# A change to a kernel

A Trainium2 kernel in raw Bass. Each change is traced through the code before it is run; then its result is given, and at the end why.

## The inputs

From the reference program:

~~~python
D_MODEL = 1024
BATCH = 1
SEQ = 1024
DEPTH = 1
ATT_HEADS = 8
HEAD_DIM = 64
D_ATT = ATT_HEADS * HEAD_DIM
Q_BLOCK = 128
ATT_SCALE = HEAD_DIM ** -0.5
FORGET_BIAS_MEAN = 2.0
D_CONV = 256
CONV_WIDTH = 31
POOL_WINDOWS = (2, 4, 8, 16)
N_POOL = len(POOL_WINDOWS)
POOL_GROUP = 64
D_POOL = N_POOL * POOL_GROUP
D_MIX = D_ATT + D_CONV + D_POOL
D_IN = 3 * D_ATT + ATT_HEADS + 2 * D_CONV + D_POOL
D_FF = 2816
FFN_CONV_WIDTH = 3
EPS = 1e-6
NEG = -1e30
DEPTH_2 = 2
CHUNK = 64
N_A_LAYERS = DEPTH_2 // 2
N_B_LAYERS = DEPTH_2 - N_A_LAYERS
RET_HEADS = 8
RET_QK_DIM = D_MODEL // RET_HEADS
RET_V_DIM = 2 * RET_QK_DIM
RET_QK_WIDTH = RET_HEADS * RET_QK_DIM
RET_WIDTH = RET_HEADS * RET_V_DIM
RET_IN_WIDTH = 2 * RET_QK_WIDTH + 2 * RET_WIDTH
DIFF_HEADS = 8
DIFF_HEAD_DIM = D_MODEL // (2 * DIFF_HEADS)
DIFF_V_DIM = 2 * DIFF_HEAD_DIM
DIFF_QK_WIDTH = DIFF_HEADS * 2 * DIFF_HEAD_DIM
DIFF_WIDTH = DIFF_HEADS * DIFF_V_DIM
DIFF_IN_WIDTH = DIFF_QK_WIDTH + DIFF_WIDTH
def setup_inputs(seed=0):
    out = dict(first_inputs(seed))
    for name, value in second_inputs(seed + 1).items():
        if name != "x":
            out[name + "_2"] = value
    return out
def setup_inputs(seed=0):
    import zlib
    import numpy as np
    out = dict(_drawn_inputs(seed))
    spreads = {}
    factors = {'q_norm_g': 7.245,
     'k_norm_g': 6.254,
     'conv_ln_g': 4.063,
     'conv_ln_b': 3.712,
     'post_norm_2': 2.973,
     'kv_norm_2': 3.611,
     'lam_q2_2': 24.224,
     'lam_k2_2': 200.0,
     'sub_norm_b_2': 105.061,
     'lam_k1_2': 3.436}
    for name, (base, spread) in spreads.items():
        noise = np.random.default_rng([zlib.crc32(name.encode()), seed]).standard_normal(out[name].shape)
        drawn = base * np.exp(spread * noise) if base else spread * noise
        out[name] = __import__('jax').numpy.asarray(drawn.astype(out[name].dtype))
    for name, factor in factors.items():
        out[name] = (out[name] * factor).astype(out[name].dtype)
    return out
~~~

## The kernel

This version passes the check below. Parts that the changes do not touch are left out, as marked.

~~~python
from contextlib import ExitStack
import math
import numpy as np
import concourse.bass as bass
from concourse import mybir
from concourse.alu_op_type import AluOpType as ALU
F32 = mybir.dt.float32
F32R = mybir.dt.float32r
BF16 = mybir.dt.bfloat16
ACT = mybir.ActivationFunctionType
AX = mybir.AxisListType.X
P = 128
S = 1024
D = 1024
KT = D // P
NB = S // P
HALF = 512
EPS = 1e-6
NEG = -1e30
ATT_PAIRS = 4
CONV_W = 31
PAD = 32
FF_TILES = 22
RET_HEADS = 8
DIFF_HEADS = 8
LAMBDA_INIT = 0.8 - 0.6 * math.exp(-0.3 * 1)
UNIT = 2048
LN_EXP = "natural_log_exp_and_others"
# ... lines 29 to 45 left out
U_ATT = 4
U_WO = U_ATT + 2 * ATT_PAIRS
U_FFN = U_WO + 4
FF_GROUPS = FF_TILES // 2
FF_LOOPS = (FF_GROUPS - 1) // 2
U_RET = U_FFN + 3 * FF_GROUPS
# ... lines 52 to 58 stand in the diff
        base0 = nc.sbuf_base
# ... lines 60 to 62 left out
        def at(name, shape, dt, off):
# ... lines 64 to 66 left out
        K = 1024
        A = at("A", [P, KT, S], F32, 0)
        HH = at("HH", [P, KT, S], F32R, 32 * K)
        HL = at("HL", [P, KT, S], F32R, 64 * K)
# ... lines 71 to 73 left out
        xr7 = at("xr7", [P, S], F32, 108 * K)
        WH = [at(f"WH{n}", [P, UNIT], F32R, (112 + 8 * n) * K) for n in range(2)]
        WL = [at(f"WL{n}", [P, UNIT], F32R, (128 + 8 * n) * K) for n in range(2)]
# ... lines 77 to 88 left out
        ones = small_at("ones", [P, P], F32)
        small = small_at("small", [P, 16, 8], F32)
        tinyp = small_at("tinyp", [P, 8], F32)
        carry = small_at("carry", [P, 16], F32)
        epsc = small_at("epsc", [P, 1], F32)
# ... lines 94 to 96 left out
        def work(name, shape, dt, off):
            return at(name, shape, dt, W0 + off)
        def ps(name, cols):
            return ctx.enter_context(nc.psum_tensor(name, [P, cols], F32))
        PB = [ps("PB0", 1024), ps("PB1", 1024)]
        TBB, OBB = ps("TBB", 1024), ps("OBB", 1024)
        TB = [TBB[:, 0:HALF], TBB[:, HALF:1024]]
        OB = [OBB[:, 0:HALF], OBB[:, HALF:1024]]
        def sem(name):
            return ctx.enter_context(nc.semaphore(name))
        pe_done, act_done, dve_done = sem("pe_done"), sem("act_done"), sem("dve_done")
# ... lines 108 to 112 left out
        unit_begun = sem("unit_begun")
        loaded = sem("loaded")
        x_in = [sem(f"x_in{n}") for n in range(4)]
        tabs = sem("tabs")
        spilled = sem("spilled")
        reloaded = sem("reloaded")
        x_again = [sem(f"x_again{n}") for n in range(4)]
        stored = sem("stored")
        conv_taps = sem("conv_taps")
        pooled = sem("pooled")
        swapped = sem("swapped")
        swapped_first = [sem(f"swapped_first{n}") for n in range(4)]
        cleared = sem("cleared")
# ... lines 126 to 128 left out
        def p_(name, n=0, m=None):
            a, k = PAR[name]
            return par[:, a + n:a + n + (k - n if m is None else m)]
# ... lines 132 to 136 left out
            def start(self, phase, after=None):
                self.close()
                self.phase, self.base, self.names, self.iters = phase, self.total, {}, 1
                self.tiles_of = after
                if after:
                    return
                ends = [counts.get(other, {}).get(phase, (1,))[0] for other in ("pe", "act", "dve")]
                if ends[0]:
                    self.e.wait_ge(pe_done, ends[0])
                if ends[1]:
                    self.e.wait_ge(act_done, ends[1])
                if ends[2]:
                    self.e.wait_ge(dve_done, ends[2])
# ... lines 150 to 155 left out
            def mark(self, name):
                assert name not in self.names, name
                self.names[name] = len(self.names) + 1
                return 1
        def at_mark(x, other, name, i=None):
            got = counts.get(other, {}).get(x.phase)
            if got is None:
                return 1
            base, per, names = got
            return base + names[name] if i is None else i * per + (base + names[name])
        def done_in(other, phase, name):
            got = counts.get(other, {}).get(phase)
            return got[0] + got[2][name] if got else 1
# ... lines 169 to 178 left out
        def mm3(pe, out, wh, wl, xh, xl, start, stop):
            first = pe.e.matmul(out, wh, xh, start=start, stop=False)
            pe.e.matmul(out, wh, xl, start=False, stop=False)
            return pe.e.matmul(out, wl, xh, start=False, stop=stop), first
        def unit(pe, n, i=None, per=0):
            pe.e.wait_ge(unit_split, n + 1 if i is None else i * per + (n + 1))
            pe.fresh = True
            return n % 2
        def low_part(dve, n, i=None, per=0):
            s = n % 2
            full = 16 * (n // 2 + 1) if i is None else i * (8 * per) + 16 * (n // 2 + 1)
            dve.e.wait_ge(raw_full[s], full)
            dve.e.wait_ge(hi_full[s], full)
            dve.e.tensor_tensor(WL[s][:, :], RAW[:, :], WH[s][:, :].bitcast(F32),
                                ALU.subtract).then_inc(unit_split, 1)
# ... lines 194 to 212 left out
        def dense_unit(pe, outs, slot, xh, xl, names, order=range(KT), each=None, begun=False):
            order = list(order)
            for k in order:
                if pe.tiles_of:
                    pe.e.wait_ge(dve_done, tile_ready(pe, k))
                for tile in range(2):
                    for h in range(2):
                        c = tile * 1024 + k * P
                        last, first = mm3(pe, outs[tile][:, h * HALF:(h + 1) * HALF],
# ... lines 222 to 225 left out
                        if pe.fresh:
                            first.then_inc(unit_begun, 1)
                            pe.fresh = False
                        if k == order[-1] and names[tile][h]:
                            last.then_inc(pe_done, pe.mark(names[tile][h]))
# ... lines 231 to 236 stand in the diff
                            skip_group_check=True)
        def halves(pe, out, w, x, name, start=True, stop=True):
            for h in range(2):
                mm = pe.e.matmul(out[:, h * HALF:(h + 1) * HALF], w, x[:, h * HALF:(h + 1) * HALF],
# ... lines 241 to 243 left out
        sqn = work("sqn", [P, 4, S], F32, 0)
        sq8 = work("sq8", [P, KT, S], F32, 0)
        rbn = work("rbn", [P, S], F32, 16 * K)
        tmn = work("tmn", [P, 2, S], F32, 20 * K)
        def norm_pe(pe, ph, squares="own"):
# ... lines 249 to 292 left out
        def norm_act(act, ph, squares="own"):
# ... lines 294 to 300 left out
        def norm_dve(dve, ph, gain, squares="own", lows=()):
            dve.start(ph)
            pairs_dve(dve, squares, lows)
            def low(k):
                dve.e.wait_ge(act_done, at_mark(dve, "act", f"hi{k}"))
                dve.e.tensor_tensor(HL[:, k, :], tmn[:, k % 2, :], HH[:, k, :].bitcast(F32),
                                             ALU.subtract).then_inc(dve_done, dve.mark(f"lo{k}"))
# ... lines 308 to 330 left out
        def total_pe(pe, ph, before, buf, bank):
            pe.start(ph, before)
            warm(pe, bank, 3)
            pe.e.wait_ge(dve_done, done_in("dve", before, f"acc{KT - 1}"))
            halves(pe, TBB, ones[:, :], buf[:, 0, :], "total")
# ... lines 336 to 343 left out
        def total_act(act, ph, out):
            act.start(ph)
            act.e.preload_act_table_set(LN_EXP)
            act.e.wait_ge(pe_done, at_mark(act, "pe", "total"))
            roots(act, TBB, out)
        def xs_pieces():
            return [io["xs"].rearrange("(k p) s -> p k s", p=P)[:, 2 * n:2 * n + 2, :] for n in range(4)]
# ... lines 351 to 361 left out
        def post_dve(dve, ph, gain, xr_of, split):
            dve.start(ph)
            dve.e.wait_ge(act_done, at_mark(dve, "act", "root"))
            def low(k):
                dve.e.wait_ge(act_done, at_mark(dve, "act", f"hi{k}"))
                dve.e.tensor_tensor(HL[:, k, :], A[:, k, :], HH[:, k, :].bitcast(F32),
                                    ALU.subtract).then_inc(dve_done, dve.mark(f"lo{k}"))
            for k in range(KT):
# ... lines 370 to 373 left out
                if k % 2 == 0:
                    dve.e.wait_ge(x_again[k // 2], 16 if split else (48 if k == 6 else 32))
                dve.e.wait_ge(dve_done, at_mark(dve, "dve", f"t{k}"))
                dve.e.tensor_tensor(A[:, k, :], tmn[:, k % 2, :], xr_of(k), ALU.add).then_inc(dve_done, dve.mark(f"add{k}"))
                if split and k:
# ... lines 379 to 390 stand in the diff
        def spill(act):
            act.e.dma_start(io["xs"].rearrange("(k p) s -> p k s", p=P), A[:, :, :]).then_inc(spilled, 16)
# ... lines 393 to 400 left out
        def out_pe(pe, ph, u0, after, order):
            pe.start(ph, after)
            dense_unit(pe, PB, u0 % 2, HH, HL, ((None, "d0"), (None, "d1")), order, None, True)
            for m in range(2, KT):
                if m % 2 == 0:
                    slot = unit(pe, u0 + m // 2)
                if m >= 2:
                    pe.e.wait_ge(dve_done, at_mark(pe, "dve", f"y{m - 2}"))
                dense(pe, PB[m % 2], slot, m % 2, HH, HL, f"d{m}")
        def out_act(act, ph, add):
            act.start(ph)
            if add:
                act.e.dma_start(A[:, 2:KT, :], io["xT"].rearrange("(k p) s -> p k s", p=P)[:, 2:KT, :]).then_inc(
                    reloaded, 16)
            else:
                act.e.wait_ge(spilled, 16 + 64)
                for n in range(3):
                    act.e.dma_start(XRB[:, 2 * n:2 * n + 2, :], xs_pieces()[n]).then_inc(x_again[n], 16)
                act.e.dma_start(XRB[:, 6, :], xs_pieces()[3][:, 0, :]).then_inc(x_again[3], 16)
                act.e.dma_start(xr7[:, :], xs_pieces()[3][:, 1, :]).then_inc(x_again[3], 16)
            for k in range(KT):
                square_act(act, k, lambda k: f"y{k}")
        def out_dve(dve, ph, u0, add, nth=0):
# ... lines 424 to 589 left out
        DB, AO = OB[1], OB[0]
# ... lines 591 to 604 left out
        ot = work("ot", [P, NB, P], F32, 40 * K)
# ... lines 606 to 612 left out
        sg = work("sg", [P, S], F32, 36 * K)
# ... lines 614 to 616 left out
        DIFF_PLAN = [[("g", 0, 0, 4)], [("g", 0, 4, 8)], [("g", 1, 0, 8)], [("q", 0, 0, 8)], [("q", 1, 0, 8)],
                     [("k", 0, 0, 8)], [("k", 1, 0, 8)], [("v", 0, 0, 8)], [("v", 1, 0, 2)], [("v", 1, 2, 8)]]
# ... lines 619 to 623 left out
        def transposes(pe, dst, src, blocks, name):
            for c, b in enumerate(blocks):
                mm = pe.e.transpose(dst[:, c * P:(c + 1) * P], src(b), c_("ident"))
            mm.then_inc(pe_done, pe.mark(name))
        def project(pe, part, i, u0, ahead, freed, bank=DB, begun=False):
# ... lines 629 to 635 left out
            for k in range(k0, k1):
# ... lines 637 to 639 left out
                mm, first = mm3(pe, bank[:, :], WH[n % 2][:, c:c + P], WL[n % 2][:, c:c + P],
# ... lines 641 to 645 left out
            pe.tiles_of = None
            if k1 == KT:
                mm.then_inc(pe_done, pe.mark(f"D{x}{h}"))
        def square_sums(pe, x, h, i):
# ... lines 650 to 656 stand in the diff
                if t:
                    for c in range(2):
                        pe.e.wait_ge(act_done, at_mark(pe, "act", f"e{c}_{t - 1}", i))
                for b in range(0, n if not forget else 0, HALF):
                    w = max(256, min(HALF, n - b))
                    for q_part, k_part in ((qh, kh), (qh, kl), (ql, kh)):
                        for c in range(2):
                            rows = slice(64 * c, 64 * c + 64)
# ... lines 665 to 684 left out
                                    pe_done, pe.mark(f"s{c}_{t}"))
# ... lines 686 to 694 stand in the diff
                    pe.e.wait_ge(act_done, at_mark(pe, "act", f"e{c}_{t}", i))
# ... lines 696 to 754 left out
            for g in range(2):
                transposes(pe, TB[g], lambda b: vF[:, b * P:(b + 1) * P], range(4 * g, 4 * g + 4), f"vt{g}")
# ... lines 757 to 765 stand in the diff
                    pe.e.wait_ge(act_done, at_mark(pe, "act", "vt1", i))
# ... lines 767 to 773 left out
                if forget:
# ... lines 775 to 787 stand in the diff
        def norm_half_act(act, x, h, i, bank=DB):
            e, cols = act.e, slice(h * HALF, (h + 1) * HALF)
            act.e.wait_ge(pe_done, at_mark(act, "pe", f"D{x}{h}", i))
            e.activation((qN if x == "q" else kN)[:, cols], bank[:, :], ACT.Copy).then_inc(
# ... lines 792 to 809 left out
        def rope_half_act(act, x, h, i, bank=DB, first=False):
            act.e.wait_ge(pe_done, at_mark(act, "pe", f"D{x}{h}", i))
            act.e.activation(rope_buffers(x, h, i, first)[0], bank[:, :], ACT.Copy).then_inc(act_done, act.mark(f"raw{x}{h}"))
        def rope_half_dve(dve, x, h, i, first=False):
# ... lines 814 to 824 left out
            e.tensor_tensor(dst[:, cols], dst[:, cols], turned, ALU.add).then_inc(dve_done, dve.mark(f"{x}{h}T"))
        def value_half_act(act, h, i, bank=DB):
# ... lines 827 to 833 stand in the diff
                n = (t + 1) * P
                e.wait_ge(dve_done, at_mark(act, "dve", f"m{c}_{t}", i))
                e.activation((E0, E1)[c][:, 0:n], PB[c][:, 0:n], ACT.Exp, bias=small[:, c, t:t + 1],
# ... lines 837 to 858 left out
            def row_out(t):
                e.wait_ge(pe_done, at_mark(act, "pe", f"pv{t}", i))
                if forget:
                    e.activation(oT[:, t * P:(t + 1) * P], AO[:, 0:P], ACT.Copy).then_inc(act_done, act.mark(f"o{t}"))
                else:
                    e.wait_ge(dve_done, at_mark(act, "dve", f"r{t}", i))
                    e.activation(ot[:, t, :], AO[:, 0:P], ACT.Copy, scale=small[:, 6, t:t + 1]).then_inc(
                        act_done, act.mark(f"o{t}"))
            for t in range(NB):
# ... lines 868 to 874 left out
                if not forget and more and t == NB - 1:
                    e.wait_ge(dve_done, at_mark(act, "dve", "q1T", i))
                    e.activation(qh[:, :], qN[:, :], ACT.Copy, scale=0.125).then_inc(act_done, act.mark("cq"))
# ... lines 878 to 885 stand in the diff
                for k in early[t] if t < len(early) else ():
# ... lines 887 to 905 stand in the diff
                e.preload_act_table_set(LN_EXP)
            if more and forget:
# ... lines 908 to 920 stand in the diff
                e.tensor_reduce(small[:, c, t:t + 1], PB[c][:, 0:(t + 1) * P], AX, ALU.max,
# ... lines 922 to 965 left out
# ... lines 966 to 971 stand in the diff
# ... lines 972 to 981 left out
                for k in early[t] if t < len(early) else ():
                    low_tile(dve, k)
# ... lines 984 to 989 stand in the diff
                part_dve(dve, NB)
            if more:
# ... lines 992 to 995 left out
        def low_scores(dve, i):
# ... lines 997 to 1000 left out
            dve.e.tensor_tensor(kl[:, :], kN[:, :], kh[:, :].bitcast(F32),
                                ALU.subtract).then_inc(dve_done, dve.mark("kl"))
# ... lines 1003 to 1026 stand in the diff
                                  HH[:, k, half], HL[:, k, half], k == ks[0], k == ks[-1])
                if pe.fresh:
                    first.then_inc(unit_begun, 1)
                    pe.fresh = False
            last.then_inc(pe_done, pe.mark(f"part{t}"))
        def whole_pe(pe, n, k, start):
            pe.e.wait_ge(dve_done, at_mark(pe, "dve", f"lo{k}"))
            for m in range(2):
                c = m * 1024 + k * P
                for h in range(2):
# ... lines 1037 to 1051 stand in the diff
            dve.e.tensor_tensor(A[:, m, half], A[:, m, half], DB[:, :], ALU.add).then_inc(
                dve_done, dve.mark(f"part{t}"))
# ... lines 1054 to 1123 left out
            def root(n):
                x, h = FIRST[n]
                e.wait_ge(pe_done, at_mark(act, "pe", f"n{x}{h}"))
                if n >= 2:
                    e.wait_ge(dve_done, at_mark(act, "dve", f"N{FIRST[n - 2][0]}{FIRST[n - 2][1]}"))
                e.activation(rbf[n % 2][:, :], (DB, AO)[n % 2][:, :], ACT.Ln, bias=epsc[:, 0:1]).then_inc(
                    act_done, act.mark(f"r{x}{h}"))
                e.wait_ge(act_done, at_mark(act, "act", f"r{x}{h}"))
                e.activation(rbf[n % 2][:, :], rbf[n % 2][:, :], ACT.Exp, scale=-0.5).then_inc(
                    act_done, act.mark(f"rr{x}{h}"))
# ... lines 1134 to 1246 left out
        CONV_OUT = [OBB, TBB]
# ... lines 1248 to 1354 left out
        def ffn_pe(pe, ph, steps, u0, n=None):
# ... lines 1356 to 1396 left out
        def ffn_act(act, ph, steps, u0, j0, n=None):
# ... lines 1398 to 1446 left out
        def ffn_dve(dve, ph, steps, u0, j0, n=None):
# ... lines 1448 to 1537 left out
        SM = work("SM", [P, NB, P], F32, 8 * K)
# ... lines 1539 to 1543 left out
        on = work("on", [P, NB, 256], F32, 16 * K)
# ... lines 1545 to 1808 left out
        def lam_end_dve(dve):
            e = dve.e
            dve.e.wait_ge(act_done, at_mark(dve, "act", "exp"))
# ... lines 1812 to 1817 stand in the diff
            pe.iters = DIFF_HEADS - 1
# ... lines 1819 to 1825 stand in the diff
                def block_out(t):
                    e.wait_ge(act_done, at_mark(act, "act", f"o{t}", i))
                    if t:
# ... lines 1829 to 1849 stand in the diff
            with e.Fori(0, DIFF_HEADS - 1) as i:
# ... lines 1851 to 1853 left out
# ... lines 1854 to 1860 stand in the diff
                e.wait_ge(spilled, 16 + 64)
                e.wait_ge(act_done, at_mark(dve, "act", "silu", i))
                for g in range(2):
                    e.wait_ge(pe_done, at_mark(dve, "pe", f"ot{g}", i))
                    e.scalar_tensor_tensor(
# ... lines 1866 to 1878 stand in the diff
            with e.Fori(0, DIFF_HEADS - 1) as i:
# ... lines 1880 to 1885 left out
        def _(sp):
# ... lines 1887 to 1920 left out
            with sp.Fori(0, DIFF_HEADS - 2) as i:
                gained(U_DIFF + 3, i)
                swaps(i)
                gained(U_DIFF + 4, i)
            gained(U_DIFF + 3, DIFF_HEADS - 2)
# ... lines 1926 to 1931 stand in the diff
                if n >= 2:
                    pool.wait_ge(unit_begun, m * 2 + n)
                pool.dma_start(WH[n % 2][:, :], source.rearrange("u p n -> p (u n)")).then_inc(hi_full[n % 2], 16)
# ... lines 1935 to 1991 left out
        def _(e):
# ... lines 1993 to 2002 left out
            if STOP > 5:
                total_pe(pe, "norm_a", "ffn_last", sqn, PB[0])
                ret_pe(pe, "ret")
                total_pe(pe, "post_a", "ret_last", sqr, PB[0])
                warm(pe, OBB, 3)
                pe.e.wait_ge(act_done, at_mark(pe, "act", "root"))
# ... lines 2009 to 2016 stand in the diff
        def _(e):
            act = Engine(e, "act")
            e.dma_start(par[:, :], io["par"]).then_inc(loaded, 16)
# ... lines 2020 to 2029 left out
            if STOP > 5:
                norm_a_act(act, "norm_a")
                ret_act(act, "ret")
# ... lines 2033 to 2042 stand in the diff
            dve = Engine(e, "dve")
            dve.start("set")
            e.memset(ones[:, :], 1.0).then_inc(dve_done, dve.mark("ones"))
# ... lines 2046 to 2054 left out
            if STOP > 5:
                ret_tabs_dve(dve, "norm_a")
                ret_dve(dve, "ret")
# ... lines 2058 to 2065 stand in the diff
def constants():
# ... lines 2067 to 2089 left out
    for half in (64, 32):
# ... lines 2091 to 2097 left out
def lay_out(x):
# ... lines 2099 to 2109 left out
    put("post_b", tiles(x["post_norm_2"][1]))
# ... lines 2111 to 2122 left out
    units = np.zeros((NU, P, UNIT), np.float32)
    def cols(w, a, n=P):
# ... lines 2125 to 2151 left out
        units[n] = rows(x["w_down"][0], g * 256, 256)
# ... lines 2153 to 2155 left out
    for h in range(RET_HEADS):
        n = U_RET + 4 * h
        two(n, cols(w, h * P), cols(w, 1024 + h * P))
# ... lines 2159 to 2164 stand in the diff
        two(n + 1, cols(x["w_in_b_2"][0], 1024 + h * P), cols(x["w_kv_2"], 1024 + h * P))
    return par, units
def program(new, arrays, stop=None):
    counts = {}
    for _ in range(2):
        nc = new("TRN2", target_bir_lowering=False, num_devices=1)
        io = {n: nc.dram_tensor(n, a.shape, F32, kind="ExternalInput").ap() for n, a in arrays.items()}
        io["out"] = nc.dram_tensor("out", (D, S), F32, kind="ExternalOutput").ap()
        io["xs"] = nc.dram_tensor("xs", (D, S), F32, kind="Internal").ap()
        io["gu"] = nc.dram_tensor("gu", (2 * DIFF_HEADS, P, UNIT), F32, kind="Internal").ap()
# ... lines 2175 to 2181 left out
    par, units = lay_out(x)
# ... lines 2183 to 2187 left out
~~~

## The check

Each version is built for the chip and then run in the instruction-level simulator with its race detector on. The run must end, and the outputs must be finite and agree with the reference within bounds. A version can fail by a data race, a semaphore race, a deadlock, NaN or inf, wrong values, a read of memory that it has not written, or a refusal by the build. The simulator fills memory that was never written with NaN and refuses most reads of bytes that still belong to an earlier tile.

## Change 1, to the kernel above

~~~diff
--- before.py
+++ after.py
@@ -52,7 +52,7 @@
 U_DIFF = U_RET + 4 * RET_HEADS
 U_WOB = U_DIFF + 2 * DIFF_HEADS
 U_WOA = U_RET + 4 * (RET_HEADS - 1)
-NU = U_WOB + 4
+NU = U_WOB + 6
 def build(nc, io, counts, stop=None):
     made = {"pe": {}, "act": {}, "dve": {}}
     with ExitStack() as ctx:
@@ -231,6 +231,8 @@
                 if each:
                     each(k)
             pe.tiles_of = None
+        def cols_of(h):
+            return slice(h * HALF, (h + 1) * HALF)
         def warm(pe, bank, n, cols=HALF):
             for _ in range(n):
                 pe.e.matmul(bank[:, 0:cols], c_("ident"), con[:, 0:cols], start=True, stop=True,
@@ -379,12 +381,6 @@
                     low(k - 1)
             if split:
                 low(KT - 1)
-        def post_b_act(act, ph):
-            total_act(act, ph, rbn)
-            for n in range(4):
-                act.e.wait_ge(dve_done, at_mark(act, "dve", f"add{2 * n + 1}"))
-                act.e.dma_start(io["out"].rearrange("(k p) s -> p k s", p=P)[:, 2 * n:2 * n + 2, :],
-                                A[:, 2 * n:2 * n + 2, :]).then_inc(stored, 16)
         XRB = work("XRB", [P, 7, S], F32, 28 * K)
         def xr_last(k):
             return xr7[:, :] if k == KT - 1 else XRB[:, k, :]
@@ -650,7 +646,7 @@
             pe.e.wait_ge(act_done, at_mark(pe, "act", f"raw{x}{h}", i))
             pe.e.matmul(DB[:, :], c_("blk"), sqh[:, :], start=True, stop=True).then_inc(
                 pe_done, pe.mark(f"n{x}{h}"))
-        def attend_pe(pe, i, forget, plan, u0, more, fill=None):
+        def attend_pe(pe, i, forget, plan, u0, more, fill=None, late=None):
             last_evac = [None]
             def scores(t):
                 n = (t + 1) * P
@@ -686,9 +682,7 @@
             def turn_bank(t, c, g):
                 return TB[c if forget and t < 4 else g]
             def turn(t, c):
-                if not more and not forget and not c and t in PART_ROWS[False]:
-                    part_pe(pe, t, False)
-                elif not more and t and not c and not (forget and t in PART_ROWS[True]):
+                if not more and t and not c and not (forget and t in PART_ROWS[True]) and not (late and t > 5):
                     warm(pe, TB[0], 1 if forget else 2)
                 src = (E0, E1)[c]
                 if forget:
@@ -757,9 +751,13 @@
             for t in range(NB):
                 projections(t)
                 if forget and not more and t in PART_ROWS[True]:
-                    part_pe(pe, t, True)
+                    part_pe(pe, t)
+                if late:
+                    late(t, 0)
                 if t:
                     values(t - 1)
+                if late:
+                    late(t, 1)
                 if fill:
                     fill(t)
                 if t == 0:
@@ -775,13 +773,15 @@
                     turn(t, 1)
             projections(NB)
             if forget and not more:
-                part_pe(pe, NB, True)
+                part_pe(pe, NB)
+            if late:
+                late(NB, 0)
             values(NB - 1)
+            if late:
+                late(NB, 1)
+                return
             if not forget:
                 projections(NB + 1)
-            if not more and not forget:
-                for k in (4, 5):
-                    whole_pe(pe, U_WOB, k, k == 4)
             pe.e.wait_ge(dve_done, at_mark(pe, "dve", f"r{NB - 1}b" if forget else "on", i))
             for g in range(2):
                 transposes(pe, TB[g], lambda b: ot[:, b, :], range(4 * g, 4 * g + 4), f"ot{g}")
@@ -827,7 +827,7 @@
             act.e.wait_ge(pe_done, at_mark(act, "pe", f"Dv{h}", i))
             act.e.activation(vF[:, h * HALF:(h + 1) * HALF], bank[:, :], ACT.Copy).then_inc(
                 act_done, act.mark(f"rawv{h}"))
-        def attend_act(act, i, forget, plan, more, block_out=None, early=(), fill=None):
+        def attend_act(act, i, forget, plan, more, block_out=None, early=(), fill=None, late=None):
             e = act.e
             busy = [None]
             def exps(t, c):
@@ -878,8 +878,14 @@
                     e.wait_ge(dve_done, at_mark(act, "dve", "k1T", i))
                     e.activation(kh[:, :], kN[:, :], ACT.Copy).then_inc(act_done, act.mark("ck"))
                 halves_out(t)
-                if t and more and True:
+                if late:
+                    late(t, 0)
+                if t and (more or late):
                     row_out(t - 1)
+                if t and late:
+                    block_out(t - 1)
+                if late:
+                    late(t, 1)
                 root_of(t)
                 if fill:
                     fill(t)
@@ -887,19 +893,21 @@
                     if not forget and k == 0:
                         e.wait_ge(pe_done, at_mark(act, "pe", "Dg1", i))
                     high_tile(act, k)
-                if not more and not forget and t in PART_ROWS[False]:
-                    part_act(act, t)
                 if not more and forget and t == 4:
                     reload_act(act)
                 if t + 1 < NB:
                     exps(t + 1, 0)
                     exps(t + 1, 1)
-                if not (more and True):
+                if not (more or late):
                     row_out(t)
-                    if block_out and t + 1 < NB:
-                        block_out(t)
-                elif block_out and t:
+                elif block_out and t and not late:
                     block_out(t - 1)
+            if late:
+                late(NB, 0)
+                row_out(NB - 1)
+                block_out(NB - 1)
+                late(NB, 1)
+                return
             if not forget:
                 e.wait_ge(dve_done, at_mark(act, "dve", "rawg1", i))
                 e.activation(sg[:, :], sg[:, :], ACT.Silu).then_inc(act_done, act.mark("silu"))
@@ -908,13 +916,12 @@
                 e.wait_ge(dve_done, at_mark(act, "dve", "Nq1", i))
                 e.activation(qT[:, :], qN[:, :], ACT.Copy, scale=0.125).then_inc(act_done, act.mark("cq"))
             if block_out:
-                if more:
-                    row_out(NB - 1)
+                row_out(NB - 1)
                 block_out(NB - 1)
             halves_out(NB if forget else NB + 1)
             if forget and more:
                 row_out(NB - 1)
-        def attend_dve(dve, i, forget, plan, u0, more, early=(), fill=None):
+        def attend_dve(dve, i, forget, plan, u0, more, early=(), fill=None, late=None):
             e = dve.e
             def maximum(t, c):
                 e.wait_ge(pe_done, at_mark(dve, "pe", f"s{c}_{t}", i))
@@ -966,6 +973,8 @@
             for t in range(NB):
                 if forget and not more and t in PART_ROWS[True]:
                     part_dve(dve, t)
+                if late:
+                    late(t, 0)
                 out_of_banks(t, 0)
                 if not forget:
                     gates(t)
@@ -984,6 +993,8 @@
                 if t + 1 < NB:
                     weights(t + 1)
                 halves_in(t)
+                if late:
+                    late(t, 1)
                 if more and t == 4:
                     low_part(dve, u0 + 3, i, 2)
             if forget and not more:
@@ -1003,24 +1014,19 @@
         HEADS = {True: ATT_PAIRS, False: DIFF_HEADS}
         MIX_EARLY = ((6,), (7,), (0,), (1,), (2,))
         DIFF_EARLY = ((), (), (0, 1), (2, 3), (4, 5), (6,))
-        PARTS = {True: (U_WO, (6, 7, 0, 1)), False: (U_WOB, (0, 1, 2, 3))}
-        PART_ROWS = {True: (5, 6, 7, 8), False: (4, 5, 6, 7)}
-        def part_of(t, forget):
-            n = PART_ROWS[forget].index(t)
-            return n // 2, slice(n % 2 * HALF, (n % 2 + 1) * HALF)
-        def part_pe(pe, t, forget):
-            (n, ks), (m, half) = PARTS[forget], part_of(t, forget)
-            if t == PART_ROWS[forget][0]:
+        PART_TILES = (6, 7, 0, 1)
+        PART_ROWS = {True: (5, 6, 7, 8), False: ()}
+        def part_of(t):
+            n = PART_ROWS[True].index(t)
+            return n // 2, cols_of(n % 2)
+        def part_pe(pe, t):
+            (n, ks), (m, half) = (U_WO, PART_TILES), part_of(t)
+            if t == PART_ROWS[True][0]:
                 unit(pe, n)
                 pe.e.wait_ge(dve_done, at_mark(pe, "dve", f"lo{ks[-1]}"))
-                if forget:
-                    pe.e.wait_ge(act_done, at_mark(pe, "act", "crt1"))
-                else:
-                    pe.e.wait_ge(dve_done, at_mark(pe, "dve", "rawg1"))
-            elif forget:
+                pe.e.wait_ge(act_done, at_mark(pe, "act", "crt1"))
+            else:
                 pe.e.wait_ge(dve_done, at_mark(pe, "dve", f"part{t - 1}"))
-            else:
-                pe.e.wait_ge(act_done, at_mark(pe, "act", f"part{t - 1}"))
             for k in ks:
                 c = m * 1024 + k * P
                 last, first = mm3(pe, DB[:, :], WH[n % 2][:, c:c + P], WL[n % 2][:, c:c + P],
@@ -1037,15 +1043,11 @@
                     half = slice(h * HALF, (h + 1) * HALF)
                     mm3(pe, PB[m][:, half], WH[n % 2][:, c:c + P], WL[n % 2][:, c:c + P],
                         HH[:, k, half], HL[:, k, half], start, False)
-        def part_act(act, t):
-            m, half = part_of(t, False)
-            act.e.wait_ge(pe_done, at_mark(act, "pe", f"part{t}"))
-            act.e.activation(A[:, m, half], DB[:, :], ACT.Copy).then_inc(act_done, act.mark(f"part{t}"))
         def reload_act(act):
             act.e.wait_ge(dve_done, at_mark(act, "dve", "lo1"))
             act.e.dma_start(A[:, 0:2, :], io["xT"].rearrange("(k p) s -> p k s", p=P)[:, 0:2, :]).then_inc(reloaded, 16)
         def part_dve(dve, t):
-            m, half = part_of(t, True)
+            m, half = part_of(t)
             dve.e.wait_ge(pe_done, at_mark(dve, "pe", f"part{t}"))
             if t == PART_ROWS[True][0]:
                 dve.e.wait_ge(reloaded, 16)
@@ -1812,6 +1814,203 @@
             e.tensor_tensor(tinyp[:, 4:5], tinyp[:, 7:8], tinyp[:, 6:7], ALU.subtract).then_inc(dve_done, dve.mark("l0"))
             dve.e.wait_ge(dve_done, at_mark(dve, "dve", "l0"))
             e.tensor_scalar(tinyp[:, 4:5], tinyp[:, 4:5], LAMBDA_INIT, None, ALU.subtract).then_inc(dve_done, dve.mark("neg_lam"))
+        LAST_ROWS = {6: (0, 1), 7: (2, 3), 8: (4, 5)}
+        LAST_ORDER = (4, 5, 6, 7, 0, 1, 2, 3)
+        LAST_UNITS = (U_WOB + 2, U_WOB + 3, U_WOB + 4, U_WOB + 5)
+        LAST_BANKS = [PB[1][:, cols_of(0)], PB[1][:, cols_of(1)], TB[1], DB, AO, PB[0][:, cols_of(0)],
+                      PB[0][:, cols_of(1)], PB[1][:, cols_of(0)]]
+        at7 = work("at7", [P, S], F32, 48 * K)
+        sqe = [work("sqe0", [P, 4, HALF], F32, 8 * K), work("sqe1", [P, 4, HALF], F32, 0)]
+        def early_bank(m):
+            return DB if m < 6 else PB[0][:, cols_of(m - 6)]
+        def out_half_pe(pe, bank, n, m, h, name):
+            for k in range(KT):
+                c = m % 2 * 1024 + k * P
+                mm, first = mm3(pe, bank, WH[n % 2][:, c:c + P], WL[n % 2][:, c:c + P], HH[:, k, cols_of(h)],
+                                HL[:, k, cols_of(h)], k == 0, k == KT - 1)
+                if pe.fresh:
+                    first.then_inc(unit_begun, 1)
+                    pe.fresh = False
+            mm.then_inc(pe_done, pe.mark(name))
+        def early_out_pe(pe, m):
+            if m % 2 == 0:
+                unit(pe, U_WOB + m // 2)
+            if m == 6:
+                pe.fresh = False
+            if m == 0:
+                pe.e.wait_ge(dve_done, at_mark(pe, "dve", "lo7_0"))
+            elif m < 6:
+                pe.e.wait_ge(act_done, at_mark(pe, "act", f"f{m - 1}"))
+            out_half_pe(pe, early_bank(m), U_WOB + m // 2, m, 0, f"f{m}")
+        def last_pe(pe, t, place):
+            if t == 5 and place == 0:
+                pe.e.wait_ge(dve_done, at_mark(pe, "dve", "on0"))
+                transposes(pe, DB, lambda b: ot[:, b, :], range(4), "ot0")
+            if t in LAST_ROWS:
+                early_out_pe(pe, LAST_ROWS[t][place])
+            if t == NB and place == 1:
+                pe.e.wait_ge(dve_done, at_mark(pe, "dve", "on1"))
+                transposes(pe, TB[0], lambda b: ot[:, b, :], range(4, NB), "ot1")
+                for m in (6, 7):
+                    early_out_pe(pe, m)
+        def last_square_act(act, j, m, h):
+            if j >= 4:
+                act.e.wait_ge(dve_done, at_mark(act, "dve", f"acc{j - 3}_{h}"))
+            act.e.wait_ge(act_done, at_mark(act, "act", f"f{m}" if h == 0 else f"y{m}"))
+            act.e.activation(sqe[h][:, 1 + (j - 1) % 3 if j else 0, :], A[:, m, cols_of(h)], ACT.Square).then_inc(
+                act_done, act.mark(f"sq{j}_{h}"))
+        def last_sum_dve(dve, j, h):
+            dve.e.wait_ge(act_done, at_mark(dve, "act", f"sq{j}_{h}"))
+            if j > 1:
+                dve.e.wait_ge(dve_done, at_mark(dve, "dve", f"acc{j - 1}_{h}"))
+            dve.e.tensor_tensor(sqe[h][:, 0, :], sqe[h][:, 0, :], sqe[h][:, 1 + (j - 1) % 3, :], ALU.add).then_inc(
+                dve_done, dve.mark(f"acc{j}_{h}"))
+        def last_act(act, t, place):
+            e = act.e
+            def out(m):
+                e.wait_ge(pe_done, at_mark(act, "pe", f"f{m}"))
+                e.activation(A[:, m, cols_of(0)], early_bank(m), ACT.Copy).then_inc(act_done, act.mark(f"f{m}"))
+            def high(h):
+                e.wait_ge(dve_done, at_mark(act, "dve", f"at{h}"))
+                e.activation(HH[:, KT - 1, cols_of(h)], at7[:, cols_of(h)], ACT.Copy).then_inc(
+                    act_done, act.mark(f"hi7_{h}"))
+            if t == 3 and place == 0:
+                e.wait_ge(dve_done, at_mark(act, "dve", "rawg1"))
+                e.activation(sg[:, :], sg[:, :], ACT.Silu).then_inc(act_done, act.mark("silu"))
+                e.preload_act_table_set(LN_EXP)
+            if t == 5 and place == 1:
+                high(0)
+            if t in LAST_ROWS:
+                if place == 0:
+                    out(LAST_ROWS[t][0])
+                else:
+                    a, b = LAST_ROWS[t]
+                    last_square_act(act, a, a, 0)
+                    out(b)
+                    last_square_act(act, b, b, 0)
+            if t == NB and place == 1:
+                high(1)
+                for m in (6, 7):
+                    out(m)
+                    last_square_act(act, m, m, 0)
+        def last_dve(dve, t, place):
+            e = dve.e
+            def scaled(h):
+                e.wait_ge(act_done, at_mark(dve, "act", f"root{h}"))
+                rows = slice(4 * h, 4 * h + 4)
+                e.tensor_tensor(ot[:, rows, :], ot[:, rows, :],
+                                small[:, 11, rows].unsqueeze(2).to_broadcast([P, 4, P]),
+                                ALU.mult).then_inc(dve_done, dve.mark(f"on{h}"))
+            def gated(h):
+                e.wait_ge(act_done, at_mark(dve, "act", "silu"))
+                e.wait_ge(pe_done, at_mark(dve, "pe", f"ot{h}"))
+                e.scalar_tensor_tensor(at7[:, cols_of(h)], (DB, TB[0])[h][:, :], tinyp[:, 5:6],
+                                       sg[:, cols_of(h)], ALU.mult, ALU.mult).then_inc(dve_done, dve.mark(f"at{h}"))
+            def low(h):
+                e.wait_ge(act_done, at_mark(dve, "act", f"hi7_{h}"))
+                e.tensor_tensor(HL[:, KT - 1, cols_of(h)], at7[:, cols_of(h)],
+                                HH[:, KT - 1, cols_of(h)].bitcast(F32), ALU.subtract).then_inc(
+                                    dve_done, dve.mark(f"lo7_{h}"))
+            if (t, place) == (4, 1):
+                scaled(0)
+            elif (t, place) == (5, 0):
+                gated(0)
+            elif (t, place) == (5, 1):
+                low(0)
+            elif (t, place) == (6, 1):
+                low_part(dve, U_WOB + 1)
+            elif (t, place) == (7, 1):
+                last_sum_dve(dve, 1, 0)
+                low_part(dve, U_WOB + 2)
+            elif t == NB:
+                last_sum_dve(dve, 2, 0)
+                last_sum_dve(dve, 3, 0)
+                scaled(1)
+                low_part(dve, U_WOB + 3)
+                gated(1)
+                last_sum_dve(dve, 4, 0)
+                low(1)
+                for j in (5, 6, 7):
+                    last_sum_dve(dve, j, 0)
+        def last_total_pe(pe, h, bank):
+            pe.e.wait_ge(dve_done, at_mark(pe, "dve", "acc7_1") if h else done_in("dve", "diff_last", "acc7_0"))
+            pe.e.matmul(bank, ones[:, :], sqe[h][:, 0, :], start=True, stop=True).then_inc(
+                pe_done, pe.mark(f"total{h}"))
+        def last_out_pe(pe, ph):
+            pe.start(ph, "diff_last")
+            pe.tiles_of = None
+            pe.e.wait_ge(dve_done, done_in("dve", "diff_last", "lo7_1"))
+            for j, m in enumerate(LAST_ORDER):
+                n = LAST_UNITS[j // 2]
+                if j >= 4 and j % 2 == 0:
+                    unit(pe, n)
+                elif j == 2:
+                    pe.fresh = True
+                if j == 3:
+                    pe.e.wait_ge(act_done, done_in("act", "diff_last", "f7"))
+                if j == 7:
+                    pe.e.wait_ge(act_done, at_mark(pe, "act", f"y{LAST_ORDER[0]}"))
+                out_half_pe(pe, LAST_BANKS[j], n, m, 1, f"d{m}")
+                if j == 1:
+                    last_total_pe(pe, 0, TB[0])
+            warm(pe, OBB, 3)
+            last_total_pe(pe, 1, TB[1])
+        def last_out_act(act, ph):
+            e = act.e
+            act.start(ph)
+            e.wait_ge(spilled, 16 + 64)
+            for h in range(2):
+                for n in range(3):
+                    e.dma_start(XRB[:, 2 * n:2 * n + 2, cols_of(h)], xs_pieces()[n][:, :, cols_of(h)]).then_inc(x_again[n], 16)
+                e.dma_start(XRB[:, 6, cols_of(h)], xs_pieces()[3][:, 0, cols_of(h)]).then_inc(x_again[3], 16)
+                e.dma_start(xr7[:, cols_of(h)], xs_pieces()[3][:, 1, cols_of(h)]).then_inc(x_again[3], 16)
+            def root(h):
+                e.wait_ge(pe_done, at_mark(act, "pe", f"total{h}"))
+                e.activation(rbn[:, cols_of(h)], TB[h][:, :], ACT.Ln, scale=1.0 / D, bias=epsc[:, 0:1]).then_inc(
+                    act_done, act.mark(f"ln{h}"))
+                e.wait_ge(act_done, at_mark(act, "act", f"ln{h}"))
+                e.activation(rbn[:, cols_of(h)], rbn[:, cols_of(h)], ACT.Exp, scale=-0.5).then_inc(
+                    act_done, act.mark(f"root{h}"))
+            for j, m in enumerate(LAST_ORDER):
+                e.wait_ge(pe_done, at_mark(act, "pe", f"d{m}"))
+                e.activation(A[:, m, cols_of(1)], LAST_BANKS[j], ACT.Copy).then_inc(act_done, act.mark(f"y{m}"))
+                last_square_act(act, j, m, 1)
+                if j == 1:
+                    root(0)
+            root(1)
+        def last_out_dve(dve, ph):
+            e = dve.e
+            dve.start(ph)
+            def tile(k, h):
+                if k == 0:
+                    e.wait_ge(act_done, at_mark(dve, "act", f"root{h}"))
+                if k >= 2:
+                    e.wait_ge(dve_done, at_mark(dve, "dve", f"add{k - 2}_{h}"))
+                e.scalar_tensor_tensor(tmn[:, k % 2, cols_of(h)], A[:, k, cols_of(h)], p_("post_b", k, 1),
+                                       rbn[:, cols_of(h)], ALU.mult, ALU.mult).then_inc(dve_done, dve.mark(f"t{k}_{h}"))
+                if k % 2 == 0:
+                    e.wait_ge(x_again[k // 2], 16 + (32 if k == 6 else 16) * (h + 1))
+                e.wait_ge(dve_done, at_mark(dve, "dve", f"t{k}_{h}"))
+                e.tensor_tensor(A[:, k, cols_of(h)], tmn[:, k % 2, cols_of(h)], xr_last(k)[:, cols_of(h)],
+                                ALU.add).then_inc(dve_done, dve.mark(f"add{k}_{h}"))
+            last_sum_dve(dve, 1, 1)
+            for k in range(3):
+                tile(k, 0)
+            low_part(dve, U_WOB + 4)
+            last_sum_dve(dve, 2, 1)
+            for k in (3, 4):
+                tile(k, 0)
+            last_sum_dve(dve, 3, 1)
+            tile(5, 0)
+            last_sum_dve(dve, 4, 1)
+            low_part(dve, U_WOB + 5)
+            tile(6, 0)
+            last_sum_dve(dve, 5, 1)
+            tile(7, 0)
+            for j in (6, 7):
+                last_sum_dve(dve, j, 1)
+            for k in range(KT):
+                tile(k, 1)
         def diff_pe(pe, ph):
             first_pe(pe, ph + "_first", False, U_DIFF)
             pe.start(ph)
@@ -1819,7 +2018,7 @@
             with pe.e.Fori(0, DIFF_HEADS - 1) as i:
                 attend_pe(pe, i, False, DIFF_PLAN, U_DIFF, True)
             pe.start(ph + "_last")
-            attend_pe(pe, None, False, DIFF_PLAN, U_DIFF, False)
+            attend_pe(pe, None, False, DIFF_PLAN, U_DIFF, False, None, lambda t, place: last_pe(pe, t, place))
         def diff_act(act, ph):
             e = act.e
             def body(i, more):
@@ -1829,21 +2028,23 @@
                         e.wait_ge(act_done, at_mark(act, "act", f"ss{t - 1}", i))
                     e.activation(sqd[:, :], ot[:, t, :], ACT.Square, accum_out=small[:, 9, t:t + 1]).then_inc(
                         act_done, act.mark(f"ss{t}"))
-                    if t == NB - 1:
+                    if not more and t in (3, NB - 1):
+                        h, rows = t // 4, slice(t - 3, t + 1)
+                        e.wait_ge(act_done, at_mark(act, "act", f"ss{t}"))
+                        e.activation(small[:, 10, rows], small[:, 9, rows], ACT.Ln, scale=1.0 / P,
+                                     bias=epsc[:, 0:1]).then_inc(act_done, act.mark(f"ln{h}"))
+                        e.wait_ge(act_done, at_mark(act, "act", f"ln{h}"))
+                        e.activation(small[:, 11, rows], small[:, 10, rows], ACT.Exp, scale=-0.5).then_inc(
+                            act_done, act.mark(f"root{h}"))
+                    elif t == NB - 1:
                         e.wait_ge(act_done, at_mark(act, "act", f"ss{NB - 1}", i))
                         e.activation(small[:, 10, :], small[:, 9, :], ACT.Ln, scale=1.0 / P,
                                      bias=epsc[:, 0:1]).then_inc(act_done, act.mark("ln"))
                         e.wait_ge(act_done, at_mark(act, "act", "ln", i))
                         e.activation(small[:, 11, :], small[:, 10, :], ACT.Exp, scale=-0.5).then_inc(
                             act_done, act.mark("root"))
-                attend_act(act, i, False, DIFF_PLAN, more, block_out, () if more else DIFF_EARLY)
-                if not more:
-                    k = DIFF_HEADS - 1
-                    for g in range(2):
-                        cols = slice(g * HALF, (g + 1) * HALF)
-                        e.wait_ge(dve_done, at_mark(act, "dve", f"at{g}"))
-                        e.activation(HH[:, k, cols], A[:, k, cols], ACT.Copy).then_inc(
-                            act_done, act.mark(f"hi{k}_{g}"))
+                attend_act(act, i, False, DIFF_PLAN, more, block_out, () if more else DIFF_EARLY, None,
+                           None if more else lambda t, place: last_act(act, t, place))
             first_act(act, ph + "_first", False)
             act.start(ph)
             act.iters = DIFF_HEADS - 1
@@ -1854,7 +2055,11 @@
         def diff_dve(dve, ph):
             e = dve.e
             def body(i, more):
-                attend_dve(dve, i, False, DIFF_PLAN, U_DIFF, more, () if more else DIFF_EARLY)
+                attend_dve(dve, i, False, DIFF_PLAN, U_DIFF, more, () if more else DIFF_EARLY, None,
+                           None if more else lambda t, place: last_dve(dve, t, place))
+                if not more:
+                    last_dve(dve, NB, 0)
+                    return
                 e.wait_ge(act_done, at_mark(dve, "act", "root", i))
                 e.tensor_tensor(ot[:, :, :], ot[:, :, :], small[:, 11, :].unsqueeze(2).to_broadcast([P, NB, P]),
                                 ALU.mult).then_inc(dve_done, dve.mark("on"))
@@ -1866,13 +2071,6 @@
                         A[:, tile_of(i, DIFF_HEADS), g * HALF:(g + 1) * HALF].rearrange("p a n -> p (a n)"),
                         TB[g][:, :], tinyp[:, 5:6], sg[:, g * HALF:(g + 1) * HALF],
                         ALU.mult, ALU.mult).then_inc(dve_done, dve.mark(f"at{g}"))
-                if not more:
-                    k = DIFF_HEADS - 1
-                    for g in range(2):
-                        cols = slice(g * HALF, (g + 1) * HALF)
-                        e.wait_ge(act_done, at_mark(dve, "act", f"hi{k}_{g}"))
-                        e.tensor_tensor(HL[:, k, cols], A[:, k, cols], HH[:, k, cols].bitcast(F32),
-                                        ALU.subtract).then_inc(dve_done, dve.mark(f"lo{k}_0" if g == 0 else f"lo{k}"))
             first_dve(dve, ph + "_first", False, U_DIFF)
             dve.start(ph)
             dve.iters = DIFF_HEADS - 1
@@ -1926,6 +2124,12 @@
             swaps(DIFF_HEADS - 2)
             for n in range(U_WOB, NU):
                 plain(n, 0)
+            steps.phase = "w_out_b"
+            for h in range(2):
+                for n in range(4):
+                    sp.wait_ge(dve_done, at_mark(steps, "dve", f"add{2 * n + 1}_{h}"))
+                    sp.dma_start(io["out"].rearrange("(k p) s -> p k s", p=P)[:, 2 * n:2 * n + 2, cols_of(h)],
+                                 A[:, 2 * n:2 * n + 2, cols_of(h)]).then_inc(stored, 16)
         @block.gpsimd
         def _(pool):
             def high(n, m, source):
@@ -2009,8 +2213,7 @@
                 warm(pe, OBB, 2)
             if STOP > 6:
                 diff_pe(pe, "diff")
-                out_pe(pe, "w_out_b", U_WOB, "diff_last", (6, 7))
-                total_pe(pe, "post_b", "w_out_b", sqn, OBB)
+                last_out_pe(pe, "w_out_b")
             idle(pe, "store")
             pe.close()
         @block.scalar
@@ -2033,10 +2236,9 @@
                 post_a_act(act, "post_a")
             if STOP > 6:
                 diff_act(act, "diff")
-                out_act(act, "w_out_b", False)
-                post_b_act(act, "post_b")
+                last_out_act(act, "w_out_b")
             act.start("store")
-            e.wait_ge(stored, 64)
+            e.wait_ge(stored, 128)
             act.close()
         @block.vector
         def _(e):
@@ -2058,8 +2260,7 @@
                 post_dve(dve, "post_a", "post_a", lambda k: XR[:, k, :], True)
             if STOP > 6:
                 diff_dve(dve, "diff")
-                out_dve(dve, "w_out_b", U_WOB, False)
-                post_dve(dve, "post_b", "post_b", xr_last, False)
+                last_out_dve(dve, "w_out_b")
             idle(dve, "store")
             dve.close()
     return made
@@ -2159,6 +2360,7 @@
         two(n + 1, *(cols(w, 2048 + h * 256 + j * P) for j in range(2)))
         two(n + 2, *(cols(w, 4096 + h * 256 + j * P) for j in range(2)))
         units[n + 3] = rows(x["w_out_a_2"][0], h * 256, 256)
+    units[U_WOB + 4:NU] = units[U_WOB:U_WOB + 2]
     for h in range(DIFF_HEADS):
         n = U_DIFF + 2 * h
         two(n, cols(x["w_in_b_2"][0], h * P), cols(x["w_kv_2"], h * P))
~~~

### Trace

1. Hunks in order.
- `NU = U_WOB + 6`: two more weight units, filled later by `units[U_WOB + 4:NU] = units[U_WOB:U_WOB + 2]`.
- `cols_of` is added. `post_b_act` is removed.
- `attend_pe`, `attend_act` and `attend_dve` gain `late(t, place)`. The old partial products of the last differential head (`part_act`, and `whole_pe` calls) go.
- `block_out` and `row_out` of the last head move to one row later.
- New names: `at7` (work 48K, 4K), `sqe[0]` (8K to 16K), `sqe[1]` (0 to 8K), `LAST_BANKS`, `early_out_pe`, `last_pe/act/dve`, `last_out_pe/act/dve`.
- `block_out` makes `root0` and `root1` over small rows 10 and 11.
- SP stores `out` in eight DMAs on `stored`. ACT waits 128.
- `x_again[0..3]` now takes DMAs per half of the columns.

2. Weight order. `LAST_ORDER` is 4,5,6,7,0,1,2,3 on units +2,+3,+4,+5. Units +4 and +5 copy units 0 and 1, which hold tiles 0,1 and 2,3. `c = m % 2 * 1024 + k * P` picks the right half each time. The values match.

3. Does slot recycling survive reuse of units +2 and +3? The pool queue waits `unit_begun >= m * 2 + n` before loading unit n, so unit n-1 must have begun. Unit +2 begins at m=4 (t=8, place 0). Unit +3 is used for m=6,7, but `pe.fresh = False` withholds its increment until `elif j == 2: pe.fresh = True`. By then j=0,1 have finished with unit +2, so +4 may replace it. At j=4 unit +4 begins and +5 may replace +3, last used at j=3. One increment per unit, in order.

4. Is there a cycle in rows 4 and 5? ACT at t=4: `row_out(3)`, `block_out(3)`, `root0`. DVE (4,1): `scaled(0)` waits `root0`, gives `on0`. PE (5,0) waits `on0`, gives `ot0` in DB. DVE (5,0) `gated(0)` waits `silu` (ACT (3,0)) and `ot0`, gives `at0`. ACT (5,1) gives `hi7_0`; DVE (5,1) gives `lo7_0`. Each points back to something already issuable. `rawg1`, which ACT (3,0) awaits, is in left-out DVE lines; the old PE wait before row 4's transposes puts it before `out_of_banks(4, 0)`.

5. Rows 6 to 8. PE (6,0): unit 0, `lo7_0`, f0. ACT (6,0) copies f0; PE (6,1) waits it, f1. DVE (6,1) `low_part(U_WOB + 1)` needs unit 0 begun, which (6,0) did. PE (7,0) uses +1; DVE (7,1) splits +2; PE (8,0) uses it. DVE at NB: acc2, acc3, `scaled(1)` on `root1`, split +3, `gated(1)` on `ot1`, acc4, `low(1)` on `hi7_1`. ACT (8,1): sq4, out 5, sq5 (waits acc2), then `high(1)`. No cycle. The split of unit 0 itself is in left-out lines.

6. Early tiles. DVE `low_tile(6)` at t=5 stands before `late(5, 1)`, so `lo7_0` covers lo0 to lo6 and the A tiles are free for f0. HH and HL are complete in columns 0 to 511 for m=0.

7. Square slots: j=0 goes to slot 0, j=1,2,3 to 1,2,3, j=4 to 1 after acc1, j=7 to 1 after acc4. The reuse waits `acc{j-3}` fit. What else lives at 0 to 16K and 48K during attention stands in left-out lines.

8. PSUM in `last_out_pe`. j=0,1 take the two banks of PB[1]; PE's wait for `lo7_1` at the start of the phase comes after `e1_7`. TB[0] for `total0` was read by `at1`, before `lo7_1`. j=3 waits `f7`, which covers DB (f5), AO (o7) and PB[0] (f6, f7). j=7 waits `y4` before retaking PB[1] bank 0.

9. The warm matmuls then write `OBB[:, 0:512]`, which is AO, holding d0 from j=4. Is `y0` read by then? No direct wait: j=7 asks only for `y4`. But j=6 calls `unit(pe, U_WOB + 5)`, whose split DVE issues after `last_sum_dve(dve, 4, 1)`, which waits `sq4_1`; ACT issues that square after awaiting `y0`. So the split orders the warm matmuls. TB[1] for `total1` waits `acc7_1`, after y6. Both closed.

10. Stores. SP waits `add{2n+1}_{h}` in phase `w_out_b`; 2 by 4 DMAs of 16 give 128, and ACT waits exactly 128.

11. Residual reload. ACT issues, with no wait between, for h=0 then h=1: `e.dma_start(XRB[:, 2 * n:2 * n + 2, cols_of(h)], ...).then_inc(x_again[n], 16)`, plus two DMAs per h on `x_again[3]`. `act.start(ph)` orders the overwritten work bytes, and xs is covered by `spilled`. The space side is fine.

12. The counts: each `x_again` stands at 16 from post_a (`16 if split`). DVE waits `16 + (32 if k == 6 else 16) * (h + 1)`. For k=0: h=0 wants 32, h=1 wants 48. For k=6: 48, then 80. The totals agree. But can 32 be reached without the h=0 DMA having landed?

13. For n=0 both DMAs are in flight together, 16 increments each. Nothing holds the h=1 DMA until DVE has passed the h=0 wait. The Trainium skill (DMA: Bandwidth & Descriptors) states that completion is not FIFO per issuing engine, and that two DMAs in flight on one semaphore can fill each other's count. So 32 can be 16 + 10 from h=0 + 6 from h=1, with h=0 columns still missing. `tile(0, 0)` then reads `xr_last(0)[:, 0:512]`. The same holds for n=1, 2 and for x_again[3], where four DMAs share one count and the wait is for 48 of 80.

14. Does something else order it? DVE waits `root0` first, which depends on total0 and the early squares, none on the XRB loads. There is no `wait_ge(x_again...)` on ACT or elsewhere in the printed phase. The removed form waited for all that was in flight: `(48 if k == 6 else 32)`, with one DMA on n<3 and two on n=3. The new half waits are intermediate values.

15. Weighing. The loop order, banks, unit recycling and store counts hold on the printed lines. The shared count on `x_again` is present on every schedule: the wait for 32 is open to increments from either of two unordered DMAs. A race detector should name it as a semaphore race at the first half wait, before any value check; a data race on XRB is the same fault seen from the memory side. Left-out buffer offsets remain a smaller risk. The forecast is a semaphore race on `x_again`.

Verdict before the run: it fails with a semaphore race (chance of passing: 14 in 100).

### Result

The version failed with a semaphore race.

~~~text
SemaphoreRace: DVE (I-9962) waits for semaphore $119 x_again0 >= 32, which can be met by Activation (I-7678) (incremented it to 32) and also by Activation (I-7683) (incremented it to 48): on hardware the wait may pass after either.
~~~

## Trying a fix

Step 13 found this fault: `DVE (I-9962)` is the first half's wait for 32 on `x_again0`, and `Activation (I-7678)` and `(I-7683)` are the two unordered column-half loads. Separate semaphores for the second half cure all four indexes and keep every load issued early.

~~~diff
--- before.py
+++ after.py
@@ -118,4 +118,5 @@
         reloaded = sem("reloaded")
         x_again = [sem(f"x_again{n}") for n in range(4)]
+        x_half = [sem(f"x_half{n}") for n in range(4)]
         stored = sem("stored")
         conv_taps = sem("conv_taps")
@@ -1962,7 +1963,10 @@
             for h in range(2):
                 for n in range(3):
-                    e.dma_start(XRB[:, 2 * n:2 * n + 2, cols_of(h)], xs_pieces()[n][:, :, cols_of(h)]).then_inc(x_again[n], 16)
-                e.dma_start(XRB[:, 6, cols_of(h)], xs_pieces()[3][:, 0, cols_of(h)]).then_inc(x_again[3], 16)
-                e.dma_start(xr7[:, cols_of(h)], xs_pieces()[3][:, 1, cols_of(h)]).then_inc(x_again[3], 16)
+                    e.dma_start(XRB[:, 2 * n:2 * n + 2, cols_of(h)], xs_pieces()[n][:, :, cols_of(h)]).then_inc(
+                        (x_again, x_half)[h][n], 16)
+                e.dma_start(XRB[:, 6, cols_of(h)], xs_pieces()[3][:, 0, cols_of(h)]).then_inc(
+                    (x_again, x_half)[h][3], 16)
+                e.dma_start(xr7[:, cols_of(h)], xs_pieces()[3][:, 1, cols_of(h)]).then_inc(
+                    (x_again, x_half)[h][3], 16)
             def root(h):
                 e.wait_ge(pe_done, at_mark(act, "pe", f"total{h}"))
@@ -1990,5 +1994,5 @@
                                        rbn[:, cols_of(h)], ALU.mult, ALU.mult).then_inc(dve_done, dve.mark(f"t{k}_{h}"))
                 if k % 2 == 0:
-                    e.wait_ge(x_again[k // 2], 16 + (32 if k == 6 else 16) * (h + 1))
+                    e.wait_ge((x_again, x_half)[h][k // 2], (32 if k == 6 else 16) + (0 if h else 16))
                 e.wait_ge(dve_done, at_mark(dve, "dve", f"t{k}_{h}"))
                 e.tensor_tensor(A[:, k, cols_of(h)], tmn[:, k % 2, cols_of(h)], xr_last(k)[:, cols_of(h)],
~~~

The first half waits for 32, or 48 at index 3, on `x_again`; the second waits for 16, or 32, on `x_half`. Each is now the full total of its semaphore, so no uncounted load can meet it. Four more semaphores should fit within the 256 on the core, of which some are reserved, though some declarations are left out. The main risk is a second fault that the race hid, such as a left-out buffer overlap in the new last-head code; passing remains more likely. Chance of passing: 80 in 100.

The patched version passed the check.

The run confirms that separate counts for the second half remove the race, and that no other fault stops the check in the simulator; the patched version was not run on a chip. The patch cures the fault and gives up no overlap: all ten loads are still issued with no wait between them. It costs four more semaphores. The three hunks work as one, and no printed line shows another place to mend.

## Why change 1 failed

The deciding rule is in the Trainium skill's DMA page: completion is not FIFO per issuing engine, and two DMAs in flight on one semaphore can fill each other's count. Before the change, `48 if k == 6 else 32` was the full total of each count, so no further load could meet the wait.

A chip could be harmed too: by that page the first wait can pass with part of the h=0 columns not landed, and a `tensor_tensor` that reads `xr_last(0)` could take stale bytes. That harm was not run.

The trace in hindsight. The trace's forecast was right. Step 13 decided it, after step 12 had shown that the totals agree while asking whether 32 needs the h=0 DMA. The last sentence of step 14 is too wide: only the first half's waits, 32 and 48 at index 3, are intermediate values, while the second half's 48 and 80 are the full totals. The starting 16 in step 12 was inferred from `16 if split`, and the message's 32 and 48 confirm it for `x_again[0]`. Step 4 on `rawg1` and step 7 on the other users of the work bytes rested on left-out lines. The patched version leaves those parts unchanged and passed, so in the simulator both doubts are settled, as are the unit recycling of step 3 and the warm matmuls of step 9. No second fault was named.

To carry over. When one DMA is split into several that stay in flight on the same semaphore, check that every wait is for the full total of what may be in flight. A wait for a value in between is safe only if each DMA that it does not count is ordered after the wait, or after the completion of the DMAs that it counts; otherwise give each part a semaphore of its own.
